# A change to a kernel

A Trainium2 kernel in raw Bass. Each change is traced through the code before it is run; then its result is given, and at the end why.

## The inputs

From the reference program:

~~~python
D_MODEL = 1024
BATCH = 1
SEQ = 512
DEPTH = 1
MEM_TOKENS = 256
N_MEM_HEADS = 4
DH_MEM = 128
MEM_WIDTH = N_MEM_HEADS * DH_MEM
N_DIFF_HEADS = 8
DH_DIFF = 64
DIFF_Q_WIDTH = N_DIFF_HEADS * 2 * DH_DIFF
DIFF_V_WIDTH = N_DIFF_HEADS * 2 * DH_DIFF
Q_BLOCK = 128
POOL_WINDOWS = (2, 4, 8, 16)
POOL_GROUPS = len(POOL_WINDOWS)
POOL_GROUP_WIDTH = 128
POOL_WIDTH = POOL_GROUPS * POOL_GROUP_WIDTH
N_BRANCHES = 3
IN_COLS = 2 * DIFF_Q_WIDTH + DIFF_V_WIDTH + POOL_WIDTH + MEM_WIDTH + N_BRANCHES * D_MODEL
D_FF = 2816
CONV_WIDTH = 3
NORM_EPS = 1e-6
DEPTH_2 = 2
GRID_W = 64
CTX_LEN = 256
HEAD_DIM = 64
ROPE_THETA = 10000.0
EPS = 1e-6
NEG_INF = -1e30
ATTN_SCALE = HEAD_DIM ** -0.5
A_HEADS = 8
A_KV_HEADS = 2
B_HEADS = 8
B_KV_HEADS = 2
B_WINDOW = 128
C_WIDTH = 512
C_CONV = 31
D_HEADS = 8
NA_KH = 8
NA_KW = 16
A_Q = A_HEADS * HEAD_DIM
A_KV = A_KV_HEADS * HEAD_DIM
B_Q = B_HEADS * HEAD_DIM
B_KV = B_KV_HEADS * HEAD_DIM
D_W = D_HEADS * HEAD_DIM
EVEN_IN = sum(EVEN_WIDTHS)
def setup_inputs(seed=0):
    out = dict(first_inputs(seed))
    for name, value in second_inputs(seed + 1).items():
        if name != "x":
            out[name + "_2"] = value
    return out
def setup_inputs(seed=0):
    import zlib
    import numpy as np
    out = dict(_drawn_inputs(seed))
    spreads = {}
    factors = {'lambda_k1': 3.181,
     'lambda_q2': 3.335,
     'norm_mem': 8.0,
     'conv_b': 3.311,
     'ctx_2': 5.928,
     'mod_b_2': 8.0,
     'norm_g_2': 8.0,
     'a_q_gain_2': 8.0,
     'a_k_gain_2': 8.0,
     'b_sink_2': 8.0,
     'c_dw_b_2': 42.828,
     'c_ln_g_2': 22.424,
     'c_ln_b_2': 57.481,
     'd_rpb_2': 8.0}
    for name, (base, spread) in spreads.items():
        noise = np.random.default_rng([zlib.crc32(name.encode()), seed]).standard_normal(out[name].shape)
        drawn = base * np.exp(spread * noise) if base else spread * noise
        out[name] = __import__('jax').numpy.asarray(drawn.astype(out[name].dtype))
    for name, factor in factors.items():
        out[name] = (out[name] * factor).astype(out[name].dtype)
    return out
~~~

## The kernel

This version passes the check below. Parts that the changes do not touch are left out, as marked.

~~~python
import math
from contextlib import contextmanager
import numpy as np
import concourse.bass as bass
from concourse import mybir
from concourse.alu_op_type import AluOpType as ALU
F32 = mybir.dt.float32
F32R = mybir.dt.float32r
ACT = mybir.ActivationFunctionType
AX = mybir.AxisListType.X
P = 128
EPS = 1e-6
D_MODEL, SEQ, MEM, CTX = 1024, 512, 256, 256
DT = D_MODEL // P
NB = SEQ // P
CB = CTX // P
ALL = CTX + SEQ
DIFF_HEADS, DIFF_DH = 8, 64
MEM_HEADS = 4
# ... lines 20 to 22 left out
D_FF, FT = 2816, 2816 // P
# ... lines 24 to 26 left out
CT = 512 // P
MASKED = -1e30
LARGE = 3e38
MOD_COLS = 256
# ... lines 31 to 36 left out
    at, places = 0, {}
    for name, n in ROWS.items():
        places[name] = at
# ... lines 40 to 76 left out
    q_col, k_col, _, used = near_columns()
# ... lines 78 to 96 left out
        self.at = {e: n + 1 for n, e in enumerate(self.events)}
# ... lines 98 to 101 left out
    def by(self, *event):
        event = event if len(event) > 1 else event[0]
        assert self.n < len(self.events) and self.events[self.n] == event, (self.name, event, self.events[self.n:self.n + 2])
        self.n += 1
        return self.sem, 1
ONE = lambda n: [1] * n
GATED_POOL = [1, 1, 2] * 4
JOBS = [("up_", ONE(4)), ("q", ONE(8)), ("k", ONE(8)), ("v", [0, 4] * 4), ("pg", GATED_POOL), ("qm", ONE(4)), ("km", ONE(4)),
        ("vm", [0, 2] * 2), ("agt", ONE(16)), ("mg", GATED_POOL), ("wo", ONE(8)), ("up", ONE(44)), ("dn", ONE(24)),
        ("qA", ONE(4)), ("kA", ONE(1)), ("vA", ONE(1)), ("kB", ONE(1)), ("qB", ONE(4)),
        ("vB", ONE(1)), ("ag", ONE(4)), ("bg", ONE(4)), ("wo2", ONE(8)),
        ("u0", ONE(4)), ("u1", ONE(4)), ("dq", ONE(4)), ("dk", ONE(4)), ("dv", [0, 6] * 2), ("dg", ONE(4)), ("cg", ONE(4)),
        ("wo3", ONE(8))]
# ... lines 115 to 123 stand in the diff
    return [(name, i) for i in range(start, n)]
def taken(table):
    return [(job, u) for job, pattern in table.items() for u, c in enumerate(pattern) if c != "-"]
def build(nc, a):
    PE, ACTE, DVE, POOL, SP = nc.tensor, nc.scalar, nc.vector, nc.gpsimd, nc.sync
    base = [(nc.sbuf_base + 63) // 64 * 64]
    def sb(name, shape, dt=F32):
        size = 4 * int(np.prod(shape[1:]))
        at = base[0]
        base[0] += (size + 63) // 64 * 64
        return nc.alloc_sbuf_tensor_at(name, shape, dt, offset=at)
# ... lines 135 to 137 left out
    xT = sb("x_T", [P, DT, SEQ])
    hhi, hlo = sb("h_hi", [P, DT, SEQ], F32R), sb("h_lo", [P, DT, SEQ], F32R)
    C0 = base[0]
    chi, clo = sb("c_hi", [P, DT, CTX], F32R), sb("c_lo", [P, DT, CTX], F32R)
    places, n_groups = row_places()
    cols = sb("cols", [P, n_groups * P])
# ... lines 144 to 150 stand in the diff
    modT = sb("mod_T", [P, 2, 24, 2])
    R0 = base[0]
    R_END = nc.sbuf_usable_end
    def region(at):
        pos = [at]
        def put(name, shape, dt=F32):
            size = 4 * int(np.prod(shape[1:]))
            t = nc.alloc_sbuf_tensor_at(name, shape, dt, offset=pos[0])
            pos[0] += (size + 63) // 64 * 64
            put.end = pos[0]
            assert put.end <= R_END, (name, put.end, R_END)
            return t
        return put
    ps = nc.alloc_psum_tensor("ps", [P, 8 * 512], F32)
    def bank(b, n=512, off=0, parts=P):
        return ps[0:parts, b * 512 + off:b * 512 + off + n]
# ... lines 167 to 169 left out
    def f(ap):
        return ap.bitcast(F32)
    eps = small[:, 0:1]
# ... lines 173 to 178 left out
    zero1 = small[:, 20:21]
    slopes = small[:, 24:32]
    sm = small[:, 48:80]
    hs, hrms = small[:, 96:128], small[:, 128:160]
    gsc = small[:, 160:192].rearrange("p (n t) -> p n t", n=4)
# ... lines 184 to 187 left out
    put = region(R0)
# ... lines 189 to 196 left out
    put = region(R0 + 16384)
    ahi, alo = put("a_hi", [P, DT, SEQ], F32R), put("a_lo", [P, DT, SEQ], F32R)
    yT = region(R0)("y_T", [P, DT, SEQ])
    put = region(F0)
    mhi, mlo = put("m_hi", [P, DT, MEM], F32R), put("m_lo", [P, DT, MEM], F32R)
    xin2 = region(F0)("x_again", [P, NB, D_MODEL])
    put = region(G0)
# ... lines 204 to 208 left out
    put = region(G0)
# ... lines 210 to 212 left out
    put = region(G0)
    kmT = put("km_T", [P, MEM_HEADS, MEM])
    vm = put("vm", [P, CB, MEM_HEADS * P])
    mod_sums = [[region(H0)("mod_sums0", [P, 2, MOD_COLS]), region(F0)("mod_sums0_odd", [P, 2, MOD_COLS])],
                [nc.alloc_sbuf_tensor_at("mod_sums1", [P, 2, MOD_COLS], F32, offset=C0 - 2048),
                 region(R0 + 90112)("mod_sums1_odd", [P, 2, MOD_COLS])]]
    min_ = region(H0 + 2048)("mem_in", [P, CB, D_MODEL])
    om = region(H0 + 2048)("om", [P, NB, MEM_HEADS * P])
    put = region(C0)
    xjunk = [put(f"x_squares{n}", [P, D_MODEL]) for n in range(4)]
    mod_raw = [nc.alloc_sbuf_tensor_at(f"mod_raw{p}", [P, DT * MOD_COLS], F32, offset=C0 + p * 8192) for p in range(2)]
    put = region(C0)
    sc2 = [put(f"diff_s{n}", [P, 2, SEQ]) for n in range(3)]
    aT = [put(f"diff_aT{n}", [P, SEQ]) for n in range(2)]
    put = region(C0)
# ... lines 228 to 231 left out
    put = region(R0)
    fhi, flo = put("f_hi", [P, FT, SEQ], F32R), put("f_lo", [P, FT, SEQ], F32R)
    put = region(C0)
    cbuf = [put(f"conv{n}", [P, SEQ]) for n in range(4)]
    gel = [put(f"gel{n}", [P, SEQ]) for n in range(2)]
    up_scale = put("up_scale", [P, SEQ])
# ... lines 238 to 243 stand in the diff
    kk_ = {x_: put(f"k_{x_}", [P, ALL]) for x_ in "AB"}
    kx_ = {x_: put(f"k_crossed_{x_}", [P, ALL]) for x_ in "AB"}
    v3 = {x_: put(f"v_{x_}", [P, ALL // P, P]) for x_ in "AB"}
    WORK2 = put.end
# ... lines 248 to 250 left out
    put = region(WORK2)
# ... lines 252 to 261 left out
    put = region(GATED_AT)
# ... lines 263 to 267 left out
    put = region(O0)
# ... lines 269 to 276 left out
    put = region(C0)
# ... lines 278 to 280 left out
    put = region(oend)
# ... lines 282 to 284 left out
    put = region(R0)
    dbias += [put(f"bias{n}", [P, W2]) for n in range(2, 4)]
    assert put.end <= O0
    put = region(O0 + 4 * CT * (SEQ + 2 * PADC + 2 + SEQ + SEQ))
    ohi, olo = put("o_hi", [P, DT, SEQ], F32R), put("o_lo", [P, DT, SEQ], F32R)
    put = region(C0)
    sg = [put(f"sg{n}", [P, SEQ]) for n in range(2)]
    pg = [put(f"pg{n}", [P, SEQ]) for n in range(2)]
# ... lines 293 to 299 stand in the diff
        wdiag[n] = put(f"diag_{n}", [P, width])
        wsq[n] = [put(f"square_{n}{i}", [P, width]) for i in range(2)]
# ... lines 302 to 304 left out
    for n, at in SUM_AT.items():
        put = region(at)
# ... lines 307 to 313 stand in the diff
    signals = []
    def signal(name, events):
        signals.append(Signal(nc, name, events))
        return signals[-1]
    first_chunk, n_chunks, chunk_last, round_after, n_tiles = {}, 0, [], {}, {}
    for job, ends in JOBS:
        first_chunk[job], u = n_chunks, 0
# ... lines 321 to 342 left out
    ctx_landed = nc.alloc_semaphore("ctx_landed")
# ... lines 344 to 353 left out
    chunk_lo = signal("chunk_lo", range(n_chunks))
    tile_done = signal("tile_done", [e for job, _ in JOBS for e in each(job, n_tiles[job])])
    freed_act = signal("freed_act", taken(BY_ACT))
    freed_dve = signal("freed_dve", taken(BY_DVE))
# ... lines 358 to 364 left out
    fm_turned = signal("fm_turned", each("c", DT))
    fm_act = signal("fm_act", each("c", DT))
    lam_summed = signal("lam_summed", ["sum", "row", "cols"])
    lam_exp = signal("lam_exp", [0])
    lam_spread = signal("lam_spread", [0])
# ... lines 370 to 390 stand in the diff
    maxed = signal("maxed", units)
# ... lines 392 to 423 left out
    product = signal("product", mods)
    mod_set = signal("mod_set", mods)
# ... lines 426 to 446 left out
    ffn_lo = signal("ffn_lo", range(FT))
# ... lines 448 to 483 left out
    def in_ring(name, tiles, emptied, banks=(0, 1, 2, 3)):
        for u in range(tiles):
            b = banks[u % len(banks)]
            BANK[name, u], BEFORE[name, u] = b, holder.get(b)
            EMPTIED[name, u] = emptied(u)
            holder[b] = (name, u)
# ... lines 490 to 502 left out
    in_ring("om", 4, lambda u: [ts_lo("om", u)], (2, 3))
    in_ring("mg", 16, by_table("mg"), TWO)
    in_ring("wo", 8, by_table("wo"))
# ... lines 506 to 512 stand in the diff
    in_ring("kB", 1, lambda u: [kv_taken("B", 0)], (0,))
    in_ring("qB", 4, by_table("qB"), (1, 0))
    in_ring("vB", 1, lambda u: [kv_taken("B", 1)], (6,))
    in_ring("wo2", 8, by_table("wo2"), (0, 1, 2))
    for name, n in (("u0", 4), ("u1", 4), ("dq", 4), ("dk", 4), ("dv", 12), ("cg", 4), ("wo3", 8)):
        in_ring(name, n, by_table(name), dict(dk=TWO, dv=(1, 3), cg=(1, 2, 3, 0)).get(name, (0, 1, 2, 3)))
    def ring_bank(name, u):
        return BANK[name, u]
    def wait_bank(name, u):
        if BEFORE[name, u]:
            for s in EMPTIED[BEFORE[name, u]]:
                PE.wait_ge(*s)
    def act_step(ins):
        ins.then_inc(act_chain, 1)
        chained["act"] += 1
    def act_after():
        ACTE.wait_ge(act_chain, chained["act"])
    def dve_step(ins):
        ins.then_inc(dve_chain, 1)
        chained["dve"] += 1
# ... lines 533 to 539 stand in the diff
    w_in, ev, od = a["w_in"][0], a["ev_w_in_2"][0], a["od_w_in_2"][0]
    D = D_MODEL
    def at_cols(w, start, end, width=P, r0=0, r1=D_MODEL):
        return [(w[r0:r1, c:c + width], (r1 - r0) // P, width) for c in range(start, end, width)]
    FF = D_FF
    SOURCES = dict(
        qm=at_cols(w_in, 3584, 4096), up_=at_cols(w_in, 3072, 3584), km=at_cols(a["w_mem_kv"][0], 0, 512),
        vm=at_cols(a["w_mem_kv"][0], 512, 1024), q=at_cols(w_in, 0, 1024), k=at_cols(w_in, 1024, 2048),
        v=at_cols(w_in, 2048, 3072), wo=at_cols(a["w_out"][0], 0, 1024),
        agt=[c for j in range(0, 1024, 256)
             for c in at_cols(w_in, 4096 + j, 4352 + j) + at_cols(a["w_attn_branch"][0], j, j + 256)],
        mg=[c for j in range(0, 1024, 256)
            for c in at_cols(w_in, 6144 + j, 6400 + j) + at_cols(a["w_mem_branch"][0], j, j + 256, 256, 0, 512)],
        pg=[c for j in range(0, 1024, 256)
            for c in at_cols(w_in, 5120 + j, 5376 + j) + at_cols(a["w_pool_branch"][0], j, j + 256, 256, 0, 512)],
        up=[c for i in range(FF // 256) for h in (0, FF) for c in at_cols(a["w_up"][0], h + 256 * i, h + 256 * i + 256)],
        dn=[c for t in range(8) for k in range(3)
            for c in at_cols(a["w_down"][0], P * t, P * t + P, P, 8 * k * P, min(8 * k + 8, FT) * P)],
        qA=at_cols(ev, 0, 512), qB=at_cols(ev, 1280, 1792), kA=at_cols(ev, 512, 640), vA=at_cols(ev, 640, 768), kB=at_cols(ev, 1792, 1920), vB=at_cols(ev, 1920, 2048),
        ag=at_cols(ev, 768, 1280), bg=at_cols(ev, 2048, 2560), wo2=at_cols(a["ev_w_out_2"][0], 0, 1024),
        u0=at_cols(od, 0, 256) + at_cols(od, 512, 768), u1=at_cols(od, 256, 512) + at_cols(od, 768, 1024),
        dq=at_cols(od, 1536, 2048), dk=at_cols(od, 2048, 2560), dv=at_cols(od, 2560, 3072), dg=at_cols(od, 3072, 3584),
        cg=at_cols(od, 1024, 1536), wo3=at_cols(a["od_w_out_2"][0], 0, 1024))
    CHUNKS = [c for job, _ in JOBS for c in SOURCES[job]]
    assert len(CHUNKS) == n_chunks
    def sp_chunk(c):
        src, kt, n = CHUNKS[c]
# ... lines 567 to 579 left out
        src = a["mod_w_2"][layer][:, m * MOD_COLS:(m + 1) * MOD_COLS]
        SP.dma_start(mod_raw[m % 2][:].rearrange("p (k n) -> p k n", k=DT),
                     src.rearrange("(k p) n -> p k n", p=P)).then_inc(mod_landed[m % 2], 16)
    def act_round(c):
        if c >= n_chunks:
            return
        p, n = c % PLACES, CHUNKS[c][1] * CHUNKS[c][2]
        ACTE.wait_ge(chunk_landed[p], 16 * (c // PLACES + 1))
        if c >= PLACES:
            ACTE.wait_ge(*tile_done(*chunk_last[c - PLACES]))
        ACTE.activation(whi[:, p, 0:n], raw[:, p, 0:n], ACT.Copy).then_inc(*chunk_hi.by(c))
    def pool_windows():
# ... lines 592 to 601 left out
        for g, w in enumerate(POOL_WINDOWS):
# ... lines 603 to 615 left out
            POOL.wait_ge(pool_step, steps[0])
            POOL.tensor_tensor(upT[:, g, POOL_PAD:], cur[:, POOL_PAD:], upT[:, g, POOL_PAD:],
                               ALU.subtract).then_inc(*windows.by(g))
            POOL.wait_ge(*windows(g))
            yield
    def pool_squares():
        total = wdiag["h2"][:]
        for t in range(1, DT):
            POOL.wait_ge(*squared("h2", t))
# ... lines 625 to 635 stand in the diff
            if c >= first_chunk["q"] + 4:
                next(means, None)
# ... lines 638 to 641 left out
    def chunk_views(c):
        _, kt, n = CHUNKS[c]
        return [t[:, c % PLACES, 0:kt * n].rearrange("p (k n) -> p k n", k=kt) for t in (whi, wlo)]
# ... lines 645 to 647 left out
    def mm3(out, whi_, wlo_, xhi_, xlo_, first, last, flip=False):
        for n, (w, x) in enumerate(((wlo_, xhi_), (whi_, xlo_), (whi_, xhi_))):
            l, r = (x, w) if flip else (w, x)
            ins = PE.matmul(out, l, r, start=first and n == 0, stop=last and n == 2)
        return ins
    def pe_idle(n, operand, b):
        for _ in range(n):
            PE.matmul(bank(b), operand[:, 0:P], operand[:, 0:SEQ])
    def pe_tile(job, u, xs, hi, lo, kt, ready=None, order=None):
        b = ring_bank(job, u)
        wait_bank(job, u)
        for n, (xh, xl, tok_) in enumerate(xs):
# ... lines 660 to 670 left out
    def pe_gemm(job, xs, ready=None, after_tile=None, first=0, order=None):
# ... lines 672 to 719 left out
    def dve_take(job, evict, long=lambda u: False):
        for u in range(n_tiles[job]):
            if long(u):
                yield
            evict(u)
            yield
# ... lines 726 to 738 left out
    def act_copy(job, u, dst, src, scale=1.0):
        ACTE.wait_ge(*tile_done(job, u))
        ACTE.activation(dst, src, ACT.Copy, scale=scale).then_inc(*freed_act.by(job, u))
    def dve_copy(job, u, dst, src, scale=None):
# ... lines 743 to 747 left out
    def run(steps):
        for _ in steps:
            pass
    X = [(hhi, hlo, SEQ)]
    M = [(mhi, mlo, MEM)]
    C = [(chi, clo, CTX)]
    XC = X + C
    TOKENS = dict(vm=[(mhi, mlo, b) for b in range(CB)], v=[(hhi, hlo, b) for b in range(NB)],
                  dv=[(chi, clo, b) for b in range(CB)] + [(hhi, hlo, b) for b in range(NB)])
    T_COPIED = dict(qm=(qmT, SEQ, 0, P ** -0.5), up_=(upT, SEQ, POOL_PAD, None), km=(kmT, MEM, 0, None))
    def act_copied(job):
        dst, n, at, scale = T_COPIED[job]
# ... lines 760 to 764 left out
        dst, n, at, scale = T_COPIED[job]
# ... lines 766 to 769 left out
    def act_tokens(job, dst, every=False):
# ... lines 771 to 775 left out
    def dve_tokens(job, dst):
        def evict(u):
            p, n = divmod(u, len(TOKENS[job]))
# ... lines 779 to 794 stand in the diff
            wait_bank(name, t)
            for k in range(NB):
                ins = PE.transpose(bank(ring_bank(name, t), P, k * P), block(t, k), ident[:])
            ins.then_inc(*ts_turned.by(name, t))
    def act_token_to_split(name, hi, n, gain=None):
        for t in range(n):
            ACTE.wait_ge(*ts_turned(name, t))
            if gain is None:
                ACTE.activation(hi[:, t, :], bank(ring_bank(name, t)), ACT.Copy).then_inc(*ts_hi.by(name, t))
            else:
                ACTE.activation(hi[:, t, :], bank(ring_bank(name, t)), ACT.Identity, scale=gain,
                                bias=zero1).then_inc(*ts_hi.by(name, t))
    def dve_token_to_split(name, hi, lo, n, gain=None):
        for t in range(n):
            DVE.wait_ge(*ts_hi(name, t))
            if gain is None:
                DVE.tensor_tensor(lo[:, t, :], bank(ring_bank(name, t)), f(hi[:, t, :]),
                                  ALU.subtract).then_inc(*ts_lo.by(name, t))
            else:
                DVE.scalar_tensor_tensor(lo[:, t, :], bank(ring_bank(name, t)), gain, f(hi[:, t, :]),
                                         ALU.mult, ALU.subtract).then_inc(*ts_lo.by(name, t))
    def act_squares(name, src, ready):
        for t in range(DT):
            ready(t)
# ... lines 819 to 826 stand in the diff
                                start=t == 0 and b == 0, stop=t == DT - 1, skip_group_check=True)
            ins.then_inc(*sqsum.by(name, t))
    def act_squares_summed(name, src):
        ACTE.activation(wdiag[name][:], src[:, 0, :], ACT.Square).then_inc(*squared.by(name, 0))
        for t in range(1, DT):
            if t >= 3:
                ACTE.wait_ge(*summed(name, t - 2))
            ACTE.activation(wsq[name][t % 2][:], src[:, t, :], ACT.Square).then_inc(*squared.by(name, t))
    def dve_squares_summed(name):
        for t in range(1, DT):
            DVE.wait_ge(*squared(name, t))
            if t >= 2:
                DVE.wait_ge(*summed(name, t - 1))
            DVE.tensor_tensor(wdiag[name][:], wdiag[name][:], wsq[name][t % 2][:],
                              ALU.add).then_inc(*summed.by(name, t))
    def sum_bank(name):
        return 4 if name == "c1" else 7
    def pe_sum_of_sum(name, sum_, last):
        PE.wait_ge(*last)
        nb = tokens(name) // P
        for b in range(nb):
            ins = PE.matmul(bank(sum_bank(name), 1, b), sum_[:, b * P:(b + 1) * P], ones[:, 0:1], start=b == 0, stop=True,
                            skip_group_check=True)
        ins.then_inc(*sqsum.by(name, DT - 1))
    def act_rms(name, preload=True, then=ACT.Exp):
        nb = tokens(name) // P
        if preload:
            ACTE.preload_act_table(ACT.Sqrt)
        ACTE.wait_ge(*sqsum(name, DT - 1))
        ACTE.activation(statistics(name)[0][:, 0:nb], bank(sum_bank(name), nb), ACT.Sqrt, scale=1.0 / D_MODEL,
                        bias=eps).then_inc(*rms.by(name))
        if then:
            ACTE.preload_act_table(then)
    def dve_rstd(name):
        nb = tokens(name) // P
        DVE.wait_ge(*rms(name))
        DVE.reciprocal(statistics(name)[1][:, 0:nb], statistics(name)[0][:, 0:nb]).then_inc(*rstd.by(name))
    def dve_diag(name):
        nb = tokens(name) // P
        DVE.wait_ge(*rstd(name))
        for b in range(nb):
            ins = DVE.scalar_tensor_tensor(wdiag[name][:, b * P:(b + 1) * P], ident[:], statistics(name)[1][:, b:b + 1],
                                           ones[:], ALU.mult, ALU.mult)
        ins.then_inc(*diag.by(name))
    def pe_spread(name, b):
        PE.wait_ge(*diag(name))
        PE.matmul(bank(b, tokens(name)), ones[:], wdiag[name][:]).then_inc(*spread.by(name))
    def strips(ap):
        return ap.rearrange("p (c r) -> p c r", r=8)
    def grid(ap):
# ... lines 877 to 886 stand in the diff
            else:
                ACTE.activation(to(hi[:, t, 0:n]), of(wtmp[name][t % 3][:]), ACT.Identity,
                                bias=shift_of(t)).then_inc(*n_hi.by(name, t))
    def dve_apply(name, src, hi, lo, b, gain_of, shift_of=None):
# ... lines 891 to 983 left out
        rms_, _ = statistics(name)
# ... lines 985 to 990 left out
        rms_, rstd_ = statistics(name)
# ... lines 992 to 1067 left out
        DVE.tensor_scalar(nsink, bank(4, 8, 1), -1.0, None, ALU.mult).then_inc(*lam_summed.by("cols"))
    def pe_first_projections():
        pe_x()
        up_ = pe_gemm("up_", X, ready=lambda n, k: PE.wait_ge(*n_lo("h", k)))
        for _ in range(4):
# ... lines 1073 to 1086 left out
        up_ = act_copied("up_")
        for _ in range(4):
# ... lines 1089 to 1097 left out
        up_ = dve_copied("up_")
        for _ in range(4):
# ... lines 1100 to 1111 left out
    def pe_attention(x_, us, probs, probsT, before=lambda s: None):
# ... lines 1113 to 1153 left out
    def dve_attention(x_, us, probsT, scale=1.0, before=lambda s: None):
# ... lines 1155 to 1202 left out
    def act_attention(x_, us, probs, probsT, scale=1.0, before=lambda s: None):
# ... lines 1204 to 1234 left out
    def dve_weigh(layer, m):
        DVE.wait_ge(mod_landed[m % 2], 16 * (layer * MOD_CHUNKS // 2 + m // 2 + 1))
        if m >= len(mod_sums[layer]):
            DVE.wait_ge(*product(layer, m - len(mod_sums[layer])))
        w = mod_raw[m % 2][:].rearrange("p (k n) -> p k n", k=DT)
        at = chained["dve"]
        for k in range(DT):
            for n in range(2):
                out, c = mod_sum(layer, m)[:, n, :], cond[:, k, n:n + 1]
                if k == 0:
                    dve_step(DVE.scalar_tensor_tensor(out, w[:, k, :], c, zero1.to_broadcast([P, MOD_COLS]), ALU.mult, ALU.add))
                else:
                    DVE.wait_ge(dve_chain, at + 2 * k + n - 1)
                    ins = DVE.scalar_tensor_tensor(out, w[:, k, :], c, out, ALU.mult, ALU.add)
                    if (k, n) == (DT - 1, 1):
                        ins.then_inc(*weighed.by(layer, m))
                    else:
                        dve_step(ins)
    def mod_bank(layer, m):
        return (7, 3)[m % 2] if layer == 1 and m >= MOD_LATE else 4 + m % 2
    def pe_product(layer, m):
        PE.wait_ge(*weighed(layer, m))
        if m >= 2:
            PE.wait_ge(*mod_set(layer, m - 2))
        for o in range(2):
            for n in range(2):
                ins = PE.matmul(bank(mod_bank(layer, m), 1, 2 * o + n), mod_sum(layer, m)[:, n, o * P:(o + 1) * P], ones[:, 0:1])
        ins.then_inc(*product.by(layer, m))
    def dve_mod_set(layer, m):
        DVE.wait_ge(*product(layer, m))
        for o in range(2):
            t = layer * 3 * DT + 2 * m + o
            ins = DVE.tensor_scalar(mod_flat[:, t, :], bank(mod_bank(layer, m), 2, 2 * o), col("mod_b_2", t), None, ALU.add)
        ins.then_inc(*mod_set.by(layer, m))
# ... lines 1269 to 1366 left out
    def act_gated_branch(job, after=lambda u: None, before_branch=lambda: None):
# ... lines 1368 to 1381 left out
    def dve_gated_branch(job, after=lambda u: None, before_branch=lambda: None):
# ... lines 1383 to 1429 left out
        ACTE.wait_ge(*tile_done("pg", 15))
# ... lines 1431 to 1439 left out
            DVE.tensor_scalar(mdiag[:, b, :], ident[:], statistics("mem")[1][:, b:b + 1], None,
                              ALU.mult).then_inc(*diag.by("mem", b))
        for t in range(DT):
            DVE.wait_ge(*n_hi("mem", t))
            DVE.scalar_tensor_tensor(mlo[:, t, :], bank(ring_bank("mem", t), MEM), col("norm_mem", t), f(mhi[:, t, :]),
                                     ALU.mult, ALU.subtract).then_inc(*n_lo.by("mem", t))
# ... lines 1446 to 1491 left out
        at = pe_gated_branch("agt", [(ahi, alo, SEQ)], DT, lambda: pe_token_to_split(
            "ao", lambda t, k: qT[:, t, k * P:(k + 1) * P], DT, lambda t: head_scaled(t)),
            lambda n, k: PE.wait_ge(*ts_lo("ao", k)))
        for _ in range(5):
# ... lines 1496 to 1502 left out
        ACTE.activation(hrms, hs, ACT.Sqrt, scale=1.0 / P, bias=eps).then_inc(*head_rms.by(0))
# ... lines 1504 to 1604 left out
    UP_FIRST = 3
    def pe_up_first():
        views = [chunk_views(first_chunk["up"] + u) for u in range(UP_FIRST)]
        for k in range(DT):
            if k + 3 < DT:
                pe_x_back(k + 3)
            PE.wait_ge(*n_lo("h2", k))
            for u, (hi, lo) in enumerate(views):
                if k == 0:
                    PE.wait_ge(*chunk_lo(first_chunk["up"] + u))
                    wait_bank("up", u)
# ... lines 1616 to 1621 stand in the diff
        up = pe_gemm("up", X, first=UP_FIRST)
        next(up)
        pe_spread("h2", 5)
        run(up)
        for c in range(24):
            u, kk = divmod(c, 3)
            PE.wait_ge(*chunk_lo(first_chunk["dn"] + c))
            hi, lo = chunk_views(first_chunk["dn"] + c)
            if kk == 0:
                wait_bank("dn", u)
            for k in range(min(8, FT - 8 * kk)):
                kf = 8 * kk + k
                if u == 0:
# ... lines 1635 to 1646 stand in the diff
            t = 2 * i + u % 2 + (FT if u >= 2 else 0)
            w, j = cbuf[u][:], 2 * i + u - 2
# ... lines 1649 to 1651 left out
            if i >= 1 and u >= 2:
                ACTE.wait_ge(*ffn_lo(j - 2))
            ACTE.activation(w, bank(ring_bank("up", n)), ACT.Identity, scale=col("conv_w", t + 4 * FT),
                            bias=col("conv_b", t)).then_inc(*ffn_id.by(n))
            if n:
                finish(n - 1)
        def finish(n):
# ... lines 1659 to 1665 left out
            else:
                ACTE.wait_ge(*ffn_prod(j))
                ACTE.activation(fhi[:, j, :], w, ACT.Copy).then_inc(*ffn_hi.by(j))
        run(act_take("up", evict))
        finish(2 * FT - 1)
        ACTE.preload_act_table(ACT.Sqrt)
        ACTE.dma_start(cin[:], a["ctx_2"][0].rearrange("(b p) d -> p b d", p=P)).then_inc(ctx_landed, 16)
# ... lines 1673 to 1678 stand in the diff
            ACTE.wait_ge(*tile_done("dn", c))
            ACTE.activation(ydn[:, u, :], b, ACT.Copy)
            if u >= 2:
                ACTE.wait_ge(*summed("down", u - 2))
# ... lines 1683 to 1688 stand in the diff
            t = 2 * i + u % 2 + (FT if u >= 2 else 0)
            w, j = cbuf[u], 2 * i + u - 2
            b = bank(ring_bank("up", n))
            DVE.wait_ge(*tile_done("up", n))
# ... lines 1693 to 1710 left out
        def remainder(n):
            i, u = divmod(n, 4)
            w, j = cbuf[u], 2 * i + u - 2
            if u >= 2:
                DVE.wait_ge(*ffn_hi(j))
                DVE.tensor_tensor(flo[:, j, :], w[:], f(fhi[:, j, :]), ALU.subtract).then_inc(*ffn_lo.by(j))
        run(dve_take("up", evict))
        gate(2 * FT - 1)
# ... lines 1719 to 1734 stand in the diff
    def shift(layer, cond_):
        return lambda t: modT[:, layer, t, cond_:cond_ + 1]
    def modulated_gain(layer, cond_):
        return lambda t: gsc[:, 2 * layer + cond_, t:t + 1]
# ... lines 1739 to 1764 left out
    def act_keys_values(x_, u):
        job = "kv"[u] + x_
        dst, b = (vT_ if u else kk_)[x_], ring_bank(job, 0)
# ... lines 1768 to 1771 left out
        ACTE.activation(dst[:, 0:CTX], bank(7 if job == "vB" else 4 + b, CTX), ACT.Copy).then_inc(*kv_taken.by(x_, u))
        act_round(first_chunk[job] + 3)
    def act_values(x_, b):
        ACTE.wait_ge(*v_turned(x_))
        for n in range(2):
            first, last = 4 * n, min(4 * n + 4, ALL // P)
            ins = ACTE.activation(v3[x_][:, first:last, :], bank(b + n, (last - first) * P).rearrange("p (k n) -> p k n", n=P),
# ... lines 1779 to 1808 stand in the diff
            PE.matmul(bank(6, 512, 0, 10), gat[:, n, :], w[:, 0:512], start=n == 0, stop=n == 4)
# ... lines 1810 to 1849 left out
        next(pairs_)
        next(at)
# ... lines 1852 to 1870 stand in the diff
        for dst, src in ((gat[:], a["t_head_gather"].rearrange("p (n c) -> p n c", n=5)),
                         (spr[:], a["t_head_spread"].rearrange("p (n c) -> p n c", n=5)), (cosT[:], a["t_rope_cos"]),
                         (sinT[:], a["t_rope_sin"]), (rotm[:], a["t_rotate"])):
# ... lines 1874 to 1880 stand in the diff
        ACTE.wait_ge(*kv_taken("A", 0))
        ACTE.wait_ge(*q_gathered(0))
        ACTE.activation(sq_tile[0][:], kk_["A"][:], ACT.Square).then_inc(*q_squared.by(4))
# ... lines 1884 to 1886 left out
        ACTE.activation(rms10[0:10, :], ps[0:10, 6 * 512:6 * 512 + ALL], ACT.Sqrt, bias=eps[0:10],
                        scale=1.0).then_inc(*head_rms10.by(0))
# ... lines 1889 to 1897 left out
    def act_cross_keys(x_):
# ... lines 1899 to 1923 stand in the diff
        at = dve_take("qB", lambda u: dve_copy("qB", u, qT3["B"][:, u, 0:CTX], bank(4 + ring_bank("qB", u), CTX),
# ... lines 1925 to 2486 left out
        def ready(n, k):
            PE.wait_ge(*(g_lo("cg", k) if k < 4 else g_lo("dg", k - 4)))
# ... lines 2489 to 2554 left out
        SP.wait_ge(out_stored, 16 * NB)
    def sync_program():
# ... lines 2557 to 2563 stand in the diff
            if c in mod_at:
                sp_mod(*mod_at[c])
            if c == first_chunk["wo"] + 4:
                SP.wait_ge(*tile_done("mg", 15))
# ... lines 2568 to 2638 left out
~~~

## The check

Each version is built for the chip and then run in the instruction-level simulator with its race detector on. The run must end, and the outputs must be finite and agree with the reference within bounds. A version can fail by a data race, a semaphore race, a deadlock, NaN or inf, wrong values, a read of memory that it has not written, or a refusal by the build. The simulator fills memory that was never written with NaN and refuses most reads of bytes that still belong to an earlier tile.

## Change 1, to the kernel above

~~~diff
--- before.py
+++ after.py
@@ -115,9 +115,8 @@
 BY_ACT = dict(up_="-A-A", q="A" * 8, k="A" * 8, v="A" * 16, pg="AA--" * 4, qm="-A-A", km="-A-A", vm="-A-A", agt="AA--" * 4,
               mg="AA--" * 4, wo="A" * 8, dn="A" * 8, qA="AAAA", qB="AAAA", u0="--AA", u1="--AA", dq="AAAA", dk="AAAA",
               dv="A" * 12)
-BY_DVE = dict(up_="D-D-", pg="--DD" * 4, qm="D-D-", km="D-D-", vm="D-D-", agt="--DD" * 4, mg="--DD" * 4, qA="DDDD",
-              qB="DDDD", wo2="D" * 8, u0="DD--", u1="DD--", cg="DDDD", wo3="D" * 8)
-NORMS = ("h", "mem", "mix", "h2", "ffn", "hx0", "c0", "hx1", "c1", "final")
+BY_DVE = dict(up_="D-D-", pg="--DD" * 4, qm="D-D-", km="D-D-", vm="D-D-", agt="--DD" * 4, mg="--DD" * 4, qB="DDDD", wo2="D" * 8, u0="DD--", u1="DD--", cg="DDDD", wo3="D" * 8)
+NORMS = ("h", "mem", "mix", "h2", "ffn", "hx0", "hx1", "c1", "final")
 MOD_CHUNKS = 3 * D_MODEL // MOD_COLS
 MOD_LATE = 2 * D_MODEL // MOD_COLS
 def each(name, n, start=0):
@@ -144,7 +143,7 @@
     ident = sb("ident", [P, P])
     ones = sb("ones", [P, P])
     small = sb("small", [P, 256])
-    stat = sb("statistics", [P, len(NORMS) + 1, 8])
+    stat = sb("statistics", [P, len(NORMS) + 2, 8])
     rowvec = sb("rowvec", [1, 16])
     djunk = nc.alloc_sbuf_tensor_at("diff_squares", [P, 2, P], F32, offset=base[0])
     lamrow = sb("lamrow", [1, 4, DIFF_DH])
@@ -238,6 +237,7 @@
     ydn = nc.alloc_sbuf_tensor_at("y_down", [P, DT, SEQ], F32, offset=C0 - 2 * 16384)
     cin = nc.alloc_sbuf_tensor_at("ctx_in", [P, CB, D_MODEL], F32, offset=C0 - 16384)
     cT = nc.alloc_sbuf_tensor_at("ctx_T", [P, DT, CTX], F32, offset=R0)
+    cin2 = nc.alloc_sbuf_tensor_at("ctx_again", [P, CB, D_MODEL], F32, offset=R0 + 71680)
     put = region(R0 + 4 * DT * CTX)
     qT3 = {x_: put(f"q_{x_}", [P, 4, ALL]) for x_ in "AB"}
     GATED_AT = put.end
@@ -293,7 +293,7 @@
     put = region(O0)
     sqc = [put(f"lsq{n}", [P, SEQ]) for n in range(CT)]
     tok = region(O0)("out_tok", [P, NB, D_MODEL])
-    WORK_AT = dict(h2=R0 + 20480, hx0=WORK2, c0=WORK2 + 12288, hx1=R0 + 14336, c1=R0 + 49152)
+    WORK_AT = dict(h2=R0 + 20480, hx0=WORK2, hx1=R0 + 14336, c1=R0 + 49152)
     wdiag, wsq, wtmp = {}, {}, {}
     for n, at in WORK_AT.items():
         put, width = region(at), CTX if n in ("c0", "c1") else SEQ
@@ -307,7 +307,7 @@
         acc[n] = put(f"sum_{n}", [P, SEQ])
         asq[n] = [put(f"sum_square_{n}{i}", [P, SEQ]) for i in range(2)]
     for n in ("mix", "ffn"):
-        put = region(C0)
+        put = region(C0 if n == "mix" else GATED_AT)
         wdiag[n] = put(f"diag_{n}", [P, SEQ])
         wtmp[n] = [put(f"scaled_{n}{i}", [P, SEQ]) for i in range(2)]
     wdiag["hx1"], wdiag["final"] = acc["layer"], acc["final"]
@@ -370,21 +370,31 @@
     cols_turned = signal("cols_turned", range(n_groups))
     cols_set = signal("cols_set", range(n_groups))
     cond_turned = signal("cond_turned", [0])
-    squared = signal("squared", [e for n in ("h2", "hx0", "c0", "layer", "c1", "final") for e in each(n, DT)])
-    summed = signal("summed", [(n, t) for n in ("mix", "down", "c0", "layer", "c1", "final")
-                               for t in range(n in ("c0", "c1"), DT)])
+    squared = signal("squared", [e for n in ("h2", "hx0", "layer", "c1", "final") for e in each(n, DT)])
+    summed = signal("summed", [(n, t) for n in ("mix", "down", "layer", "c1", "final")
+                               for t in range(n == "c1", DT)])
     h2_summed = signal("h2_summed", range(1, DT))
     cleared = signal("cleared", ["mix", "down", "layer", "final"])
     sqsum = signal("sqsum", [(n, t) for n in NORMS[2:] for t in (range(DT) if n == "hx0" else (DT - 1,))])
     by_block = each("h", NB) + each("mem", CB)
-    rms = signal("rms", by_block + list(NORMS[2:]))
-    rstd = signal("rstd", by_block + list(NORMS[2:]))
+    by_rows = by_block + ["mix", "h2"] + each("c0", CB) + list(NORMS[4:])
+    rms = signal("rms", by_rows)
+    rstd = signal("rstd", by_rows)
     diag = signal("diag", by_block + list(NORMS[2:-1]))
     spread = signal("spread", NORMS[2:-1])
-    applied = ("h2", "hx0", "c0", "hx1", "c1")
+    applied = ("h2", "hx0", "hx1", "c1")
     n_scaled = signal("n_scaled", [e for n in applied[1:] for e in each(n, DT)])
     n_hi = signal("n_hi", [e for n in ("h", "mem") + applied for e in each(n, DT)])
     n_lo = signal("n_lo", [e for n in ("h", "mem") + applied for e in each(n, DT)])
+    c_scaled = signal("c_scaled", range(DT))
+    c_turned = signal("c_turned", range(DT))
+    c_hi = signal("c_hi", range(DT))
+    c_lo = signal("c_lo", range(DT))
+    rows_normed = signal("rows_normed", range(CB))
+    gains_set = signal("gains_set", range(2))
+    qa_ctx = signal("qa_ctx", range(4))
+    qa_ctx_taken = signal("qa_ctx_taken", range(4))
+    again_ctx_landed = nc.alloc_semaphore("ctx_again_landed")
     x_added = signal("x_added", each("mix", DT) + each("ffn", DT))
     units = [("mem", s) for s in range(16)]
     scored = signal("scored", units)
@@ -506,7 +516,6 @@
     in_ring("x", 8, lambda u: [x_added("mix", u)], (4, 5, 3))
     in_ring("up", 44, lambda u: [ffn_tap(u)])
     in_ring("dn", 8, by_table("dn"))
-    in_ring("c", 8, lambda u: [fm_act("c", u)])
     in_ring("qA", 4, by_table("qA"))
     in_ring("kA", 1, lambda u: [kv_taken("A", 0)], (0,))
     in_ring("vA", 1, lambda u: [kv_taken("A", 1)], (1,))
@@ -533,7 +542,7 @@
     def dve_after():
         DVE.wait_ge(dve_chain, chained["dve"])
     def statistics(name):
-        i = (NORMS + ("ln",)).index(name)
+        i = (NORMS + ("ln", "c0")).index(name)
         return stat[:, i, 0:4], stat[:, i, 4:8]
     def tokens(name):
         return CTX if name in ("mem", "c0", "c1") else SEQ
@@ -625,11 +634,16 @@
             if t >= 2:
                 POOL.wait_ge(*h2_summed(t - 1))
             POOL.tensor_tensor(total, total, wsq["h2"][t % 2][:], ALU.add).then_inc(*h2_summed.by(t))
+    def pool_c(t):
+        POOL.wait_ge(*c_hi(t))
+        POOL.tensor_tensor(clo[:, t, :], c_work(t), f(chi[:, t, :]), ALU.subtract).then_inc(*c_lo.by(t))
     def gpsimd_program():
         means = pool_windows()
         for c in range(n_chunks):
             if c == first_chunk["up"] + 4:
                 pool_squares()
+            for t in C_CHUNKS.get(c - first_chunk["dn"] - 3, ()):
+                pool_c(t)
             p, n = c % PLACES, CHUNKS[c][1] * CHUNKS[c][2]
             POOL.wait_ge(*chunk_hi(c))
             POOL.tensor_tensor(wlo[:, p, 0:n], raw[:, p, 0:n], f(whi[:, p, 0:n]), ALU.subtract).then_inc(*chunk_lo.by(c))
@@ -779,16 +793,17 @@
             if n % 2 == 0:
                 dve_copy(job, u, dst[:, n, p * 256:(p + 1) * 256], bank(ring_bank(job, u), 256))
         return dve_take(job, evict)
-    def pe_feature_major(name, src, nb, waits):
-        for t in range(DT):
-            waits(t)
-            b = t % 4
-            for k in range(nb):
-                ins = PE.transpose(bank(b, P, k * P), src[:, k, t * P:(t + 1) * P], ident[:])
-            ins.then_inc(*fm_turned.by(name, t))
-    def act_feature_major(name, dst, nb, t):
-        ACTE.wait_ge(*fm_turned(name, t))
-        ACTE.activation(dst[:, t, :], bank(t % 4, nb * P), ACT.Copy).then_inc(*fm_act.by(name, t))
+    def ctx_back_bank(t):
+        return (6, 4)[t // 2 % 2], t % 2 * CTX
+    def pe_ctx_back(t):
+        b, at = ctx_back_bank(t)
+        for k in range(CB):
+            ins = PE.transpose(bank(b, P, at + k * P), cin2[:, k, t * P:(t + 1) * P], ident[:])
+        ins.then_inc(*fm_turned.by("c", t))
+    def act_ctx_back(t):
+        b, at = ctx_back_bank(t)
+        ACTE.wait_ge(*fm_turned("c", t))
+        ACTE.activation(cT[:, t, :], bank(b, CTX, at), ACT.Copy).then_inc(*fm_act.by("c", t))
     def pe_token_to_split(name, block, n, first):
         for t in range(n):
             PE.wait_ge(*first(t))
@@ -819,8 +834,10 @@
             if t >= 2:
                 ACTE.wait_ge(*sqsum(name, t - 2))
             ACTE.activation(wsq[name][t % 2][:], src[:, t, :], ACT.Square).then_inc(*squared.by(name, t))
-    def pe_sum_squares(name):
+    def pe_sum_squares(name, between={}):
         for t in range(DT):
+            if t in between:
+                between[t]()
             PE.wait_ge(*squared(name, t))
             for b in range(NB):
                 ins = PE.matmul(bank(7, 1, b), wsq[name][t % 2][:, b * P:(b + 1) * P], ones[:, 0:1],
@@ -877,10 +894,11 @@
         return ap.rearrange("p (r c) -> p c r", r=8)
     def orders(name):
         return (strips, grid) if name == "hx1" else (lambda ap: ap, lambda ap: ap)
-    def act_apply(name, hi, shift_of=None):
+    def act_apply(name, hi, shift_of=None, beside=lambda t: None):
         n = tokens(name)
         to, of = orders(name)
         for t in range(DT):
+            beside(t)
             ACTE.wait_ge(*n_scaled(name, t))
             if shift_of is None:
                 ACTE.activation(hi[:, t, 0:n], wtmp[name][t % 3][:], ACT.Copy).then_inc(*n_hi.by(name, t))
@@ -1616,6 +1634,8 @@
                 ins = mm3(bank(ring_bank("up", u)), hi[:, k], lo[:, k], hhi[:, k, :], hlo[:, k, :], k == 0, k == DT - 1)
                 if k == DT - 1:
                     ins.then_inc(*tile_done.by("up", u))
+    C_TURNS = {(20, 1): 0, (20, 3): 1, (20, 5): 2, (21, 1): 3, (21, 3): 4, (21, 5): 5, (22, 1): 6, (22, 3): 7}
+    C_CHUNKS = {20: (0, 1, 2), 21: (3, 4, 5), 22: (6, 7)}
     def pe_ffn():
         pe_up_first()
         pe_sum_of_sum("h2", wdiag["h2"], h2_summed(DT - 1))
@@ -1635,12 +1655,42 @@
                     PE.wait_ge(*ffn_lo(kf))
                 ins = mm3(bank(ring_bank("dn", u)), hi[:, k, :], lo[:, k, :], fhi[:, kf, :], flo[:, kf, :], kf == 0,
                           kf == FT - 1)
+                if (c, k) in C_TURNS:
+                    pe_c_turn(C_TURNS[c, k])
             ins.then_inc(*tile_done.by("dn", c))
-            if kk == 0 and u:
-                pe_product(1, u - 1)
-        pe_product(1, MOD_LATE - 1)
+            if c % 2 and 3 <= c < 3 + 2 * MOD_LATE:
+                pe_product(1, (c - 3) // 2)
+        run(pe_qa_ctx(0))
         pe_sum_of_sum("ffn", acc["down"], summed("down", DT - 1))
+        at = pe_qa_ctx(1)
+        for _ in range(DT // 2):
+            next(at)
         pe_spread("ffn", 6)
+        run(at)
+        run(pe_qa_ctx(2))
+    def pe_c_turn(t):
+        if t < 2:
+            PE.wait_ge(*rows_normed(CB - 1))
+        else:
+            PE.wait_ge(*c_scaled(t - 2))
+        for k in range(CB):
+            ins = PE.transpose(bank(6 + t % 2, P, k * P), cin[:, k, t * P:(t + 1) * P], ident[:])
+        ins.then_inc(*c_turned.by(t))
+    def pe_qa_ctx(u):
+        c = first_chunk["qA"] + u
+        PE.wait_ge(*chunk_lo(c))
+        hi, lo = chunk_views(c)
+        if u == 0:
+            PE.wait_ge(*mod_set(1, MOD_LATE - 1))
+        if u >= 2:
+            PE.wait_ge(*qa_ctx_taken(u - 2))
+        for k in range(DT):
+            if u == 0:
+                PE.wait_ge(*c_lo(k))
+            ins = mm3(bank(4 + u % 2, CTX), hi[:, k, :], lo[:, k, :], chi[:, k, :], clo[:, k, :], k == 0, k == DT - 1)
+            if k == DT - 1:
+                ins.then_inc(*qa_ctx.by(u))
+            yield
     def act_ffn():
         def evict(n):
             i, u = divmod(n, 4)
@@ -1673,6 +1723,12 @@
         ACTE.wait_ge(*cleared("down"))
         def evict_down(c):
             u, kk = divmod(c, 3)
+            if c == 13:
+                act_c_rms()
+            if c == 17:
+                act_c_rows()
+            for t in C_CHUNKS.get(c, ()):
+                act_c(t)
             if kk < 2:
                 return
             b = bank(ring_bank("dn", u))
@@ -1683,6 +1739,35 @@
             ACTE.activation(asq["down"][u % 2][:], b, ACT.Square).then_inc(*freed_act.by("dn", u))
         run(act_take("dn", evict_down))
         act_rms("ffn", False, None)
+        ACTE.wait_ge(*tile_done("dn", 23))
+        ACTE.dma_start(cin2[:], a["ctx_2"][0].rearrange("(b p) d -> p b d", p=P)).then_inc(again_ctx_landed, 16)
+        act_round(first_chunk["qA"] + 3)
+    def act_c_rms():
+        rms_, _ = statistics("c0")
+        ACTE.wait_ge(ctx_landed, 16)
+        for b in range(CB):
+            act_step(ACTE.activation(ps[:, 6 * 512:8 * 512], cin[:, b, :], ACT.Square, accum_out=hs[:, 16 + b:17 + b]))
+            act_after()
+            ACTE.activation(rms_[:, b:b + 1], hs[:, 16 + b:17 + b], ACT.Sqrt, scale=1.0 / D_MODEL,
+                            bias=eps).then_inc(*rms.by("c0", b))
+    def act_c_rows():
+        for b in range(CB):
+            ACTE.wait_ge(*rstd("c0", b))
+            ACTE.activation(cin[:, b, :], cin[:, b, :], ACT.Identity, scale=statistics("c0")[1][:, b:b + 1],
+                            bias=zero1).then_inc(*rows_normed.by(b))
+    def c_work(t):
+        return mod_sums[1][t // 2 % 2][:, t % 2, :]
+    def act_c(t):
+        if t == 0:
+            ACTE.wait_ge(*product(1, MOD_LATE - 1))
+            ACTE.wait_ge(*gains_set(0))
+        if t >= 4:
+            ACTE.wait_ge(*c_lo(t - 4))
+        ACTE.wait_ge(*c_turned(t))
+        ACTE.activation(c_work(t), bank(6 + t % 2, CTX), ACT.Identity, scale=modulated_gain(0, 1)(t),
+                        bias=shift(0, 1)(t)).then_inc(*c_scaled.by(t))
+        ACTE.wait_ge(*c_scaled(t))
+        ACTE.activation(chi[:, t, :], c_work(t), ACT.Copy).then_inc(*c_hi.by(t))
     def dve_ffn():
         def evict(n):
             i, u = divmod(n, 4)
@@ -1719,16 +1804,21 @@
         remainder(2 * FT - 1)
         DVE.wait_ge(*tile_done("up", 43))
         dve_clear("down")
+        dve_gains(0)
         for c in range(24):
             u, kk = divmod(c, 3)
-            if kk == 0:
-                dve_weigh(1, u)
-                if u:
-                    dve_mod_set(1, u - 1)
+            if c % 2 == 0 and 4 <= c < 4 + 2 * MOD_LATE:
+                dve_mod_set(1, c // 2 - 2)
+            if c % 2 == 0 and c < 2 * MOD_LATE:
+                dve_weigh(1, c // 2)
+            if c == 15:
+                for b in range(CB):
+                    DVE.wait_ge(*rms("c0", b))
+                    DVE.reciprocal(statistics("c0")[1][:, b:b + 1],
+                                   statistics("c0")[0][:, b:b + 1]).then_inc(*rstd.by("c0", b))
             if kk == 2:
                 DVE.wait_ge(*freed_act("dn", u))
                 dve_add_square("down", u)
-        dve_mod_set(1, MOD_LATE - 1)
         dve_rstd("ffn")
         dve_diag("ffn")
         dve_add_normed("ffn", ydn, "norm_ffn_post")
@@ -1779,30 +1869,45 @@
                                   ACT.Copy)
         ins.then_inc(*v_taken.by(x_))
     def pe_even_projections():
-        def ctx_bank(t):
-            if t == 0:
-                PE.wait_ge(ctx_landed, 16)
-            wait_bank("c", t)
-        pe_feature_major("c", cin, CB, ctx_bank)
-        pe_sum_squares("hx0")
+        at = pe_qa_ctx(3)
+        views = [chunk_views(first_chunk["qA"] + u) for u in range(4)]
+        for t in range(DT):
+            PE.wait_ge(*squared("hx0", t))
+            for b in range(NB):
+                ins = PE.matmul(bank(7, 1, b), wsq["hx0"][t % 2][:, b * P:(b + 1) * P], ones[:, 0:1],
+                                start=t == 0 and b == 0, stop=t == DT - 1, skip_group_check=True)
+            ins.then_inc(*sqsum.by("hx0", t))
+            if t < 4:
+                next(at)
+                next(at)
+        PE.wait_ge(again_ctx_landed, 16)
+        PE.wait_ge(*x_added("ffn", DT - 1))
+        pe_ctx_back(0)
+        pe_ctx_back(1)
+        PE.wait_ge(*qa_ctx_taken(2))
+        pe_ctx_back(2)
+        pe_ctx_back(3)
+        for u in range(4):
+            wait_bank("qA", u)
+        pe_idle(8, views[3][0].rearrange("p k n -> p (k n)"), 0)
+        PE.wait_ge(*qa_ctx_taken(3))
         pe_spread("hx0", 5)
-        for n, (xh, xl, tok_) in enumerate(XC):
-            if n == 1:
-                pe_sum_of_sum("c0", wdiag["c0"], summed("c0", DT - 1))
-                pe_spread("c0", 6)
+        pe_idle(6, views[3][0].rearrange("p k n -> p (k n)"), 0)
+        def qa_step(u, k):
+            hi, lo = views[u]
+            ins = mm3(bank(ring_bank("qA", u)), hi[:, k, :], lo[:, k, :], hhi[:, k, :], hlo[:, k, :], k == 0, k == DT - 1)
+            if k == DT - 1:
+                ins.then_inc(*tile_done.by("qA", u))
+        for k in range(DT // 2):
+            PE.wait_ge(*n_lo("hx0", k))
             for u in range(4):
-                c = first_chunk["qA"] + u
-                PE.wait_ge(*chunk_lo(c))
-                hi, lo = chunk_views(c)
-                if n == 0:
-                    wait_bank("qA", u)
-                for k in range(DT):
-                    if u == 0:
-                        PE.wait_ge(*n_lo(("hx0", "c0")[n], k))
-                    ins = mm3(bank(ring_bank("qA", u) + 4 * n, tok_), hi[:, k, :], lo[:, k, :], xh[:, k, 0:tok_],
-                              xl[:, k, 0:tok_], k == 0, k == DT - 1)
-                if n == 1:
-                    ins.then_inc(*tile_done.by("qA", u))
+                qa_step(u, k)
+        for u in range(4):
+            PE.wait_ge(*fm_act("c", u))
+            pe_ctx_back(u + 4)
+            for k in range(DT // 2, DT):
+                PE.wait_ge(*n_lo("hx0", k))
+                qa_step(u, k)
         def gather(n):
             w = sq_tile[n % 4]
             PE.wait_ge(*q_squared(n))
@@ -1852,19 +1957,20 @@
         return pairs_
     KEYS_FIRST = (4, 0, 1, 2, 3)
     def act_even_projections():
-        for t in range(DT):
-            if t == 0:
-                ACTE.wait_ge(*ffn_lo(FT - 1))
-            act_feature_major("c", cT, CB, t)
-        act_round(first_chunk["qA"] + 3)
-        act_squares("hx0", xT, lambda t: ACTE.wait_ge(*x_added("ffn", t)))
+        def take_ctx(u):
+            ACTE.wait_ge(*qa_ctx(u))
+            ACTE.activation(qT3["A"][:, u, 0:CTX], bank(4 + u % 2, CTX), ACT.Copy).then_inc(*qa_ctx_taken.by(u))
+        def ready(t):
+            ACTE.wait_ge(*x_added("ffn", t))
+            if t in (3, 6):
+                take_ctx(t // 3 + 1)
+        take_ctx(0)
+        take_ctx(1)
+        act_squares("hx0", xT, ready)
         act_rms("hx0", False)
-        act_apply("hx0", hhi, shift(0, 0))
-        ACTE.wait_ge(*fm_act("c", DT - 1))
-        act_squares_summed("c0", cT)
-        act_rms("c0")
-        act_apply("c0", chi, shift(0, 1))
+        act_apply("hx0", hhi, shift(0, 0), lambda t: act_ctx_back(t - 4) if t >= 4 else None)
         def evict_a(u):
+            act_ctx_back(u + 4)
             ACTE.wait_ge(*tile_done("qA", u))
             ACTE.activation(qT3["A"][:, u, CTX:], bank(ring_bank("qA", u)), ACT.Copy).then_inc(*freed_act.by("qA", u))
         run(act_take("qA", evict_a))
@@ -1874,7 +1980,6 @@
             ACTE.dma_start(dst, src).then_inc(rope_landed, 16)
         ACTE.dma_start(band[:], a["t_band"]).then_inc(band_landed, 16)
         ACTE.wait_ge(*freed_act("qA", 3))
-        ACTE.wait_ge(*freed_dve("qA", 3))
         for n in range(4):
             ACTE.activation(sq_tile[n][:], A_tiles[n], ACT.Square).then_inc(*q_squared.by(n))
         act_keys_values("A", 0)
@@ -1899,25 +2004,19 @@
         ACTE.wait_ge(*roped(x_, 4))
         ACTE.activation(kx_[x_][HEAD:2 * HEAD, :], kk_[x_][0:HEAD, :], ACT.Copy)
         ACTE.activation(kx_[x_][0:HEAD, :], kk_[x_][HEAD:2 * HEAD, :], ACT.Copy).then_inc(*keys_crossed.by(x_))
+    def dve_gains(layer):
+        DVE.wait_ge(*mod_set(layer, (MOD_CHUNKS, MOD_LATE)[layer] - 1))
+        for cn in range(2):
+            g0 = places["norm_g_2"] + layer * DT
+            ins = DVE.scalar_tensor_tensor(gsc[:, 2 * layer + cn, :], modT[:, layer, DT:2 * DT, cn], 1.0,
+                                           cols[:, g0:g0 + DT], ALU.add, ALU.mult)
+        ins.then_inc(*gains_set.by(layer))
     def dve_even_projections():
-        DVE.wait_ge(*mod_set(1, MOD_LATE - 1))
-        for layer in range(2):
-            for cn in range(2):
-                g0 = places["norm_g_2"] + layer * DT
-                dve_step(DVE.scalar_tensor_tensor(gsc[:, 2 * layer + cn, :], modT[:, layer, DT:2 * DT, cn], 1.0,
-                                                  cols[:, g0:g0 + DT], ALU.add, ALU.mult))
+        dve_gains(1)
         dve_rstd("hx0")
-        dve_after()
+        DVE.wait_ge(*gains_set(1))
         dve_diag("hx0")
         dve_apply("hx0", xT, hhi, hlo, 5, modulated_gain(0, 0), shift(0, 0))
-        dve_squares_summed("c0")
-        dve_rstd("c0")
-        dve_diag("c0")
-        dve_apply("c0", cT, chi, clo, 6, modulated_gain(0, 1), shift(0, 1))
-        def evict_a(u):
-            DVE.wait_ge(*tile_done("qA", u))
-            DVE.tensor_copy(qT3["A"][:, u, 0:CTX], bank(4 + ring_bank("qA", u), CTX)).then_inc(*freed_dve.by("qA", u))
-        run(dve_take("qA", evict_a))
         DVE.wait_ge(*head_rms10(0))
         DVE.reciprocal(inv10[0:10, :], rms10[0:10, :]).then_inc(*head_inv10.by(0))
         DVE.wait_ge(rope_landed, 5 * 16)
@@ -2557,7 +2656,7 @@
         sp_start()
         sp_inputs()
         mod_at = {first_chunk["q"] + 2 * m: (0, m) for m in range(MOD_CHUNKS)}
-        mod_at.update({first_chunk["dn"] + max(3 * m + 2, 4): (1, m) for m in range(MOD_LATE)})
+        mod_at.update({first_chunk["dn"] + max(2 * m + 4, 4 + m): (1, m) for m in range(MOD_LATE)})
         mod_at.update({first_chunk["wo2"] + n: (1, MOD_LATE + m) for m, n in enumerate((4, 5, 8, 9))})
         for c in range(PLACES, n_chunks):
             sp_chunk(c)
~~~

### Trace

1. Hunks in order.
 - `BY_DVE` loses `qA`, and `NORMS` loses `c0`.
 - `stat` keeps a row for `c0`.
 - `cin2` is new at R0+71680.
 - The `ffn` diag and scaled tiles move from C0 to GATED_AT.
 - Signals are regrouped, with `c_*`, `rows_normed`, `gains_set` and `qa_ctx*` added.
 - The ring `c` goes.
 - `ctx_back` transposes use halves of banks 6 and 4.
 - GpSimd gets `pool_c`.
 - `pe_sum_squares` and `act_apply` gain hooks.
 - `pe_ffn`, `act_ffn` and `dve_ffn` take context normalisation, products at new chunks, and the qA context half in banks 4 and 5.
 - The even projections are rewritten.
 - `mod_at` is spaced by two.

2. Statistics. `NORMS` has 9 names, so `ln` is row 9 and `c0` is row 10. `stat` has 9+2 = 11 rows. `by_rows` places c0 0 and 1 between `h2` and `ffn`. ACT posts them at c=13 and DVE at c=15, both before `ffn`, so the `by` assertion holds.

3. Modulation pipeline. DMA indices are dn+4, 6, ..., 18 for m=0..7. DVE weighs m at c=2m, PE multiplies at c=2m+3, and DVE sets at c=2m+4. For m=0 this is 0, 3, 4; for m=4 it is 8, 11, 12; for m=7 it is 14, 17, 18. `dve_weigh(1,m)` needs `product(m-2)` from PE chunk 2m-1, and PE needs `mod_set(m-2)`, issued at DVE c=2m before that weigh. No cycle shows.

4. Context statistics. The Square writes banks 6 and 7 as junk and accumulates into `hs[:,16+b]`. `act_after()` follows each, so the Sqrt read and the next Square are ordered. `act_c_rows` waits for `rstd`, and DVE issues that at c=15 from the c=13 result. PE's first turn waits for `rows_normed(1)`, so the junk writes are over before a transpose uses bank 6 or 7.

5. Context hi/lo. `chi` and `clo` lie exactly over `mod_raw` 0 and 1. `act_c(0)` waits for `product(1,7)`, so the weighing of m=0..7 is finished. `c_work(t)` reuses a slot after four, guarded by `c_lo(t-4)`. Turn t waits for `c_scaled(t-2)`, matching bank 6+t%2. GpSimd does t=0,1,2 before chunk dn+23, t=3,4,5 before dn+24, and 6,7 before dn+25. `act_c(4)` at c=21 needs `c_lo(0)`, which GpSimd can give before `chunk_hi(dn+23)`. `act_c(7)` needs `c_lo(3)`, available once `c_hi(3)` from c=21 is in. Keys such as (20,5) exist: chunk 20 has kk=2 and k=0..5. GpSimd touches only SBUF here. This closes.

6. Placement. `qT3` ends at R0+8192+24576 = R0+32768 = GATED_AT. The `ffn` tiles take R0+32768 to R0+38912, inside `f_hi`. DVE writes them only after `rms("ffn")`, whose sum PE issued after every dn matmul. `cin2` covers R0+71680 to R0+79872 inside `f_lo`, and its DMA follows `tile_done("dn", 23)`. `hx0` work ends at R0+63488. These close.

7. qA context half. Order on PE: u=0 in bank 4 after `mod_set(1,7)`, u=1 in bank 5, then the spread in bank 6, then u=2 after `qa_ctx_taken(0)`. The `ffn` sum in bank 7 comes after PE has waited for `c_lo(7)`, so the ACT read of turn 7 is over. u=3 advances twice per t=0..3, giving all eight k. ACT takes it at t=6 and PE finishes it at t=3. No deadlock.

8. Which banks do the returning transposes share? `(6, 4)[t // 2 % 2], t % 2 * CTX` gives t=0,1 in bank 6, 2,3 in bank 4, 4,5 in bank 6, 6,7 in bank 4. The first four are guarded by `x_added("ffn", 7)` and `qa_ctx_taken(2)`. Then `PE.wait_ge(*fm_act("c", u)); pe_ctx_back(u + 4)`. For u=0 the wait covers only the copy of t=0. Transpose 4 then writes bank 6 columns 0..255, while ACT's copy of t=1 reads bank 6 columns 256..511. ACT issues that copy at `beside(5)`, after the increment PE waited for. PE has also waited for `n_lo("hx0", 3)`, which does not reach that copy. The bytes differ but the bank and quadrants are equal. The Trainium skill's PSUM page says to guard PSUM by bank and quadrant, because a TensorE write beside a ScalarE read at disjoint columns raises a collision.

9. The same shape for u=1: transpose 5 writes bank 6 columns 256..511 after `fm_act("c", 1)`, while ACT reads t=4 in that bank. Transpose 7 against copy 6 repeats it in bank 4. PE's 48 matmuls for k=0..3 probably delay step 8's transpose 4 past the copy of t=1, but that is time, not an edge.

10. What follows in bank 4? The context half of kA goes to bank 4+0, as `act_keys_values` reads `bank(... 4 + b, CTX)`. `wait_bank("kA", 0)` waits for what emptied `("qA", 0)`. That set held `freed_dve("qA", 0)` and now holds only `freed_act("qA", 0)`. ACT issues that at the end of `evict_a(0)`, while its copy of t=6, bank 4 columns 0..255, is at the start of `evict_a(2)`. PE can therefore overwrite the same bytes with no wait shown against `fm_act("c", 6)`. PE's order between qA and kA is left out; a gather placed first would bring `q_squared`, issued after `freed_act("qA", 3)`, and close this one. That does not close step 8.

11. Remaining places. `pe_idle` writes bank 0 after all four `wait_bank("qA", u)`, and `qa_step` restarts at k=0. `gains_set(0)` orders ACT's reads of `gsc` and `modT`. `hlo` overwrites `cin` and `c_work` only after the `hx0` spread, which PE issues after waiting for every `c_lo`.

12. Weighing. Space, signal order and waits of the dn phase hold. The weak place is the pairing of two transposes per bank with a guard on one of them, plus the lost bank 4 guard of kA. The likeliest failure is a reported PSUM conflict between PE and ACT in bank 6 or 4. A detector that looks only at bytes, with the gathers before kA, would let the version through, so a pass stays quite possible.

Verdict before the run: it fails with a data race (chance of passing: 42 in 100).

### Result

The version failed with a data race.

~~~text
PsumBankConflict: PSUM bank conflict (core 0): PE WRITE(ps) and the earlier Activation READ(ps) both use PSUM bank 6, partitions 0-31, and nothing orders them: the earlier instruction is Activation instruction #631 and engine PE is only synchronized with Activation instructions through #629.
Prior Instruction I-12876 : ACT Activation wait:S[fm_turned]>=2 out=[dt.float32@ctx_T_131_set+256:[[2048, 128], [1, 256]]] in=[dt.float32@ps_set+3328:[[4096, 128], [1, 256]], 0, 1, 0] func=ActivationFunctionType.Copy  update:S[fm_act]++1
Current Instruction I-6788 :  PE Matmult wait:S[fm_act]>=1 out=[dt.float32@ps_set+3072:[[4096, 128], [1, 128]]] in=[dt.float32@ident_58_set:[[128, 128], [1, 128]], dt.float32@ctx_again_132_set+512:[[2048, 128], [1, 128]]] start_tensor_calc=True stop_tensor_calc=True is_transpose=True tile_size=(128, 128) tile_position=(0, 0) 
~~~

## Trying a fix

Step 8 found this fault: PE's write at ps+3072, bank 6, is transpose 4 behind `fm_act` >= 1; Activation's read at ps+3328 is copy 1, #631, past the synchronized #629. Steps 9 and 10 name the sibling slips, transposes 5 and 7 and kA's bank 4, mended too.

~~~diff
--- before.py
+++ after.py
@@ -1904,9 +1904,10 @@
                 qa_step(u, k)
         for u in range(4):
-            PE.wait_ge(*fm_act("c", u))
+            PE.wait_ge(*fm_act("c", (1, 4, 3, 6)[u]))
             pe_ctx_back(u + 4)
             for k in range(DT // 2, DT):
                 PE.wait_ge(*n_lo("hx0", k))
                 qa_step(u, k)
+        PE.wait_ge(*fm_act("c", DT - 1))
         def gather(n):
             w = sq_tile[n % 4]
~~~

Transposes 4, 5, 6 and 7 now wait for copies 1, 4, 3 and 6, the last reads of their banks. Copy 4 opens `evict_a(0)` and copy 6 opens `evict_a(2)`; they need only transposes and tiles that PE issued earlier, so no cycle arises. The wait for copy 7 covers bank 4 before kA. No signal or space is added. The remaining risk is a later fault in left-out lines that this stop hid, such as a reader of the context queries or `cT`. Chance of passing: 80 in 100.

The patched version passed the check.

The run confirms that the bank 6 conflict is gone and that no further fault showed; the patched version was not run on a chip. The patch cures the fault with one wait per transpose, each on the last earlier copy out of its bank. PE gives up running transposes 5 and 7 beside copies 4 and 6. The wait for copy 7 was not tested alone: step 10's kA hazard rests on left-out lines, and gathers placed first would already cover it.

## Why change 1 failed

The rule is in the message and in the Trainium skill's PSUM page: two engines must not access one bank and quadrant together, even at disjoint columns. Before the change the eight context transpose groups took four banks in turn in the ring `c`, each group alone in its bank until `fm_act("c", u)` emptied it, so waiting for one copy was enough. On a chip a TensorE write beside a ScalarE read there raises `PSUM_COLLISION` and can return wrong data; the matmuls that PE issues before transpose 4 may make that rare (not run).

The trace in hindsight. The forecast was right, and step 8 decided it. Step 7 is false in "u=1 in bank 5, then the spread in bank 6": four of the eight k of u=1 run first, then the spread, then `run(at)`. Step 11 is too broad in "`hlo` overwrites `cin` and `c_work`": `cin` lies in `hlo`, but of `c_work` only the `mod_sums1` slot at C0-2048 does; the odd slot is at R0+90112. The result answers step 12's doubt: between two engines in PSUM, the checker judges by bank and quadrant, not bytes.

To carry over. When a change packs two transposes into one PSUM bank, check that each write there is ordered after every earlier copy out of that bank, and that no copy runs beside the other half's write.
